# A change to a kernel

A Trainium2 kernel in raw Bass. Each change is traced through the code before it is run; then its result is given, and at the end why.

## The inputs

From the reference program:

~~~python
D_MODEL = 2048
BATCH = 1
SEQ = 256
DEPTH = 1
GRID_W = 64
CTX_LEN = 256
MIX_WIDTH = D_MODEL
DA_HEADS = 8
DA_QK_DIM = 64
DA_V_DIM = 2 * DA_QK_DIM
DA_WIDTH = DA_HEADS * DA_V_DIM
NA_HEADS = 8
NA_HEAD_DIM = 128
NA_WIDTH = NA_HEADS * NA_HEAD_DIM
NA_WIN_ROWS = 8
NA_WIN_COLS = 16
Q_BLOCK = 128
ROPE_BASE = 10000.0
NORM_EPS = 1e-6
SUBLN_EPS = 1e-5
IN_COLS = 4 * DA_WIDTH + 4 * NA_WIDTH
NA_OFF = 4 * DA_WIDTH
CHUNK = 64
D_MIX = D_MODEL
D_CONV = D_MIX // 2
D_MLSTM = D_MIX - D_CONV
CONV_K = 3
M_HEADS = 8
M_HEAD_DIM = D_MLSTM // M_HEADS
D_IN = 3 * D_CONV + 4 * D_MLSTM + 2 * M_HEADS
PEER_HEADS = 8
N_KEYS = 128
N_EXPERTS = N_KEYS * N_KEYS
PEER_TOPK = 16
PEER_QDIM = 256
PEER_HALF = PEER_QDIM // 2
PEER_BLOCK = 128
ALPHA = (2 * DEPTH) ** 0.25
BETA = (8 * DEPTH) ** -0.25
LN_EPS = 1e-5
_drawn_inputs = setup_inputs
def setup_inputs(seed=0):
    out = dict(first_inputs(seed))
    for name, value in second_inputs(seed + 1).items():
        if name != "x":
            out[name + "_2"] = value
    return out
def setup_inputs(seed=0):
    import zlib
    import numpy as np
    out = dict(_drawn_inputs(seed))
    spreads = {}
    factors = {'norm_g': 8.0,
     'b_mod': 3.572,
     'lam_q1': 8.0,
     'lam_k1': 8.0,
     'lam_q2': 3.851,
     'lam_k2': 8.0,
     'subln_g': 8.0,
     'rpb': 8.0,
     'ln_in_b_2': 4.67,
     'conv_b_2': 8.0,
     'mh_norm_g_2': 5.159,
     'ln1_b_2': 5.065,
     'ln2_b_2': 5.616}
    for name, (base, spread) in spreads.items():
        noise = np.random.default_rng([zlib.crc32(name.encode()), seed]).standard_normal(out[name].shape)
        drawn = base * np.exp(spread * noise) if base else spread * noise
        out[name] = __import__('jax').numpy.asarray(drawn.astype(out[name].dtype))
    for name, factor in factors.items():
        out[name] = (out[name] * factor).astype(out[name].dtype)
    return out
~~~

## The kernel

This version passes the check below. Parts that the changes do not touch are left out, as marked.

~~~python
import concourse.bass as bass
from concourse import mybir
from contextlib import ExitStack, contextmanager
T = 256
D = 2048
P = 128
KT = D // P
TT = T // P
WA = 1024
HEADS = 8
SLAB = 1024
LAMBDA_INIT = 0.2
# ... lines 13 to 19 left out
C_IDENT, C_ONES, C_TRI, C_IOTA = 0, 128, 256, 384
C_PERM, C_COS, C_SIN, C_NAMASK, C_EYE8 = 512, 640, 896, 1152, 1216
C_KEEP, C_ALL = 512, 1224
H_OFFSET = 212960
@contextmanager
def loop(eng, count, step=1):
    with eng.Fori(0, count // step) as i:
        yield i * step if step > 1 else i
def peer_block_kernel(nc, io):
    F, R = mybir.dt.float32, mybir.dt.float32r
# ... lines 30 to 32 left out
    X = mybir.AxisListType.X
    ds = bass.ds
# ... lines 35 to 38 left out
    def sem(name):
        used.append(nc.alloc_semaphore(name=name))
        return used[-1]
    def clear_last_stage(pool):
        for s in to_clear:
            pool.sem_clear(s)
    @contextmanager
    def stage():
        with nc.Block() as block:
            yield block
        for s in to_clear:
            nc.release_semaphore(s)
        to_clear[:] = used
        used.clear()
    with ctx:
# ... lines 54 to 65 left out
        def past(reg, n, scale=1):
            return n if reg is None else (reg if scale == 1 else reg * scale) + n
        def pairs(eng, before, body, items=2 * HEADS):
            before()
            step = 2 * items // HEADS
            with loop(eng, HEADS - 2, 2) as h:
                for e in range(step):
                    body(h, e)
            for e in range(items - step, items):
                body(None, e)
        def wait_multiplied(eng, reg, n):
            eng.wait_ge(multiplied, halves(reg, n) + 4)
# ... lines 78 to 98 left out
        def round_slab(act, reg, m):
            raw_wait(act, (reg, m))
            for x, half in enumerate(HALVES):
                act.wait_ge(multiplied, halves(reg, m) + (x + 1))
                act.activation(w_hi[m % 2][:, half], raw[:, m % NRAW, half], ACT.Copy).then_inc(hi_ready, 1)
# ... lines 104 to 124 left out
        def token_slab(pe, outs, reg, m, g, x_hi, x_lo):
            for k in range(2):
                pe.wait_ge(lo_ready, halves(reg, m) + (k + 1))
                c = slice(k * 512, (k + 1) * 512)
                kk = 2 * g + k
                for t, out in enumerate(outs):
                    tok = slice(t * P, (t + 1) * P)
                    last = mm3(pe, out, (x_hi[:, kk, tok], x_lo[:, kk, tok]),
                               (w_hi[m % 2][:, c], w_lo[m % 2][:, c]), kk == 0, kk == KT - 1)
                last.then_inc(multiplied, 1)
        PS = ctx.enter_context(nc.psum_tensor("PS", [P, 8, 512], F))
        cst = keep("cst", [P, C_KEEP])
        ident = cst[:, C_IDENT:C_IDENT + P]
# ... lines 138 to 203 left out
        def affine_act(act, b, y, g, z_tr, parted, from_act):
# ... lines 205 to 207 left out
            for k in range(2):
                kk = 2 * b + k
                i = act.activation(y[:, b % 4, k, :], PS[:, BANKS[b % 4], k * T:(k + 1) * T], ACT.Identity,
                                   bias=lnc[:, g + 1, kk:kk + 1], scale=lnc[:, g, kk:kk + 1])
# ... lines 212 to 284 left out
        h_buf = nc.alloc_sbuf_tensor_at("h_buf", [P, TT, D], F, offset=H_OFFSET)
        stats = keep("stats", [P, TT, 4, 6])
        gate_sum = h_buf[:, 0, :]
# ... lines 288 to 290 left out
        with ExitStack() as first:
            def buf(name, shape, dt=F, where=first):
                return where.enter_context(nc.sbuf_tensor(name, shape, dt))
# ... lines 294 to 302 left out
            o_b = buf("o_b", [P, TT, WA])
            ss = buf("ss", [P, 3, HEADS, TT])
            sub_g = buf("sub_g", [P, P])
            late = first.enter_context(ExitStack())
            x_at = nc.sbuf_base
            x_hi = buf("x_hi", [P, KT, 2 * T], R, late)
            x_lo = buf("x_lo", [P, KT, 2 * T], R, late)
            def opening(q_sb, k_sb, v_sb, g_sb, at, ph):
# ... lines 311 to 337 left out
                q_staged, k_staged, shuffled, rotated, turned, copied = (
# ... lines 339 to 360 left out
                with stage() as blk:
                    @blk.sync
                    def _(sp):
# ... lines 364 to 387 left out
                    def _(pool):
                        clear_last_stage(pool)
                        small_load(pool, bm[:, :], io["mod_cols"])
                        small_load(pool, lamv[:, :, :].rearrange("p a b -> p (a b)"), bcast(io["lam_in"]))
                        small_load(pool, csta[:, :], io["consts"][:, C_KEEP:C_ALL])
                        pool.wait_ge(key_lo, 2 * KT)
                        pool.memset(gate_sum, 0.0).then_inc(gate_zero, 1)
                        pool.wait_ge(gate_zero, 1)
                        pool.dma_start(gate_sum[0:1, :], io["gate_bias"]).then_inc(gate_bias, 16)
                        pool.wait_ge(mod_mm, N_MOD)
                        for i in range(N_GATE):
                            if i >= 4:
                                pool.wait_ge(gate_added, i - 3)
                            pool.dma_start(gate_slab(i), src_gate(i)).then_inc(gate_landed[i % 4], 16)
                    @blk.tensor
                    def _(pe):
# ... lines 404 to 468 left out
                        for part, nt in ((0, 4), (1, 2)):
                            for c in range(2):
                                m1 = m0 + 20 + 16 * part + 8 * c
# ... lines 472 to 478 left out
                                b0 = 4 * ((c + 1) % 2)
# ... lines 480 to 482 left out
                    def _(act):
# ... lines 484 to 504 left out
                        def key_round(k):
# ... lines 506 to 508 left out
                            for half in HALF_KEYS:
                                act.activation(w_hi[k % 2][:, half], wk_raw[:, k % 3, half], ACT.Copy).then_inc(key_hi, 1)
                        def row_copy(k):
# ... lines 512 to 514 left out
                            act.activation(srow[:, k % 2, :], PS[:, 6 + k % 2, 0:T], ACT.Copy).then_inc(row_out, 1)
                        def rounded(k):
                            act.wait_ge(affine, k + 1)
                            act.activation(x_hi[:, k, :], xT[:, k, :], ACT.Copy).then_inc(x_round, 1)
# ... lines 519 to 522 left out
                        for k in range(KT):
# ... lines 524 to 529 left out
                            if k == 3:
                                act.wait_ge(lam_asked, 1)
                                act.activation(lam[:, 2:4], lam[:, 0:2], ACT.Exp).then_inc(lam_given, 1)
                        def key_copy(n, at):
                            if n < KB:
                                act.wait_ge(key_done, n + 1)
                            else:
                                act.wait_ge(turned, turn_of(1, n - KB) + 1)
                            act.activation(k_sb[:, n, T:2 * T], PS[:, at, T:2 * T], ACT.Copy)
                            act.activation(staged_k[:, n % KB, :], PS[:, at, 0:T], ACT.Copy).then_inc(k_staged, 1)
# ... lines 540 to 542 left out
                        for n in range(HEADS):
# ... lines 544 to 548 left out
                            if n >= 4:
                                act.wait_ge(turned, turn_of(0, n - 4) + 1)
                            act.activation(staged_q[:, n % 4, :], PS[:, 6 + n % 2, 0:T], ACT.Copy).then_inc(q_staged, 1)
# ... lines 552 to 556 left out
                        for part, dst, nt in ((0, v_sb, 4), (1, g_sb, 2)):
                            for c in range(2):
                                m1 = m0 + 20 + 16 * part + 8 * c
                                for g in range(8):
                                    round_slab(act, None, m1 + g + 1)
                                wait_multiplied(act, None, m1 + 8)
# ... lines 563 to 565 left out
                                i.then_inc(copied, 1)
                    @blk.vector
                    def _(dve):
# ... lines 569 to 575 left out
                        dve.tensor_reduce(pick2[:, :], ident[:, 0:P:16].rearrange("p (j w) -> p w j", w=2), X, ALU.add).then_inc(picks_made, 1)
# ... lines 577 to 602 left out
                        def modulate(k):
# ... lines 604 to 611 left out
                            for w in range(2):
                                part = xT[:, k, w * T:(w + 1) * T]
                                i = dve.tensor_scalar(part, part, ab[:, k, w:w + 1], mk[:, k, 0, w:w + 1], ALU.mult, ALU.add)
                            i.then_inc(affine, 1)
                        def x_rest(k):
                            dve.wait_ge(x_round, k + 1)
                            dve.tensor_tensor(x_lo[:, k, :], xT[:, k, :], x_hi[:, k, :].bitcast(F), ALU.subtract).then_inc(x_split, 1)
                        def lambda_asked():
                            step(dve.tensor_tensor(lamp[:, :, :], lamv[:, 0:4:2, :], lamv[:, 1:4:2, :], ALU.mult))
                            dve.tensor_reduce(lam[:, 0:2], lamp[:, :, :], X, ALU.add).then_inc(lam_asked, 1)
# ... lines 622 to 645 left out
                        def rope(x):
                            is_key, n = TURNS[x]
                            src = staged_k[:, n % KB, :] if is_key else staged_q[:, n % 4, :]
                            dst = (k_sb if is_key else q_sb)[:, n, 0:T]
# ... lines 650 to 655 left out
                            dve.tensor_tensor(dst, roped[:, x % 2, 0, :], roped[:, x % 2, 1, :], ALU.add).then_inc(turned, 1)
                        dve.sem_inc(lo_ready, 2 * N_MOD)
# ... lines 658 to 677 left out
            def weigh_a(dve, step, g, mean, root):
                part = (1.0 - LAMBDA_INIT) ** 2
                if g == 0:
                    dve.tensor_scalar(ss[:, 1, :, :], ss[:, 0, :, :], 1.0 / P / part, 1e-5 / part, ALU.mult, ALU.add)\
                       .then_inc(mean, 1)
                if 1 <= g < 5:
                    g3 = o_b[:, (g - 1) // 2, (g - 1) % 2 * 512:((g - 1) % 2 + 1) * 512].rearrange("p (h c) -> p h c", c=P)
                    step(dve.tensor_tensor(g3, g3, sub_g[:, None, :].broadcast_to([P, 4, P]), ALU.mult))
                if g == 5:
                    dve.wait_ge(root, 1)
                    step(dve.reciprocal(ss[:, 2, :, :], ss[:, 0, :, :]))
                if 6 <= g < 6 + HEADS:
                    for t in range(TT):
                        at = slice((g - 6) * P, (g - 5) * P)
                        dve.scalar_tensor_tensor(o_a[:, t, at], o_a[:, t, at], ss[:, 2, g - 6, t:t + 1], o_b[:, t, at],
                                                 ALU.mult, ALU.mult)
            def mask_bias(dve, n):
                if n == 0:
                    dve.wait_ge(bias_in, 64)
                b = bias[:, n // HEADS, n % HEADS, :].rearrange("p (r c) -> p r c", c=64)
                dve.tensor_tensor(b, b, na_mask[:, None, :].broadcast_to([P, 4, 64]), ALU.add)
            def project(q_a, k_a, v_a, q_sb, k_sb, v_sb, g_sb, ph):
                m0 = base["b"]
                at_ = buf("at_a", [P, 2, 512], F, ph)
                atT = buf("atT_a", [P, 2, 512], F, ph)
                junk = buf("junk_a", [P, P], F, ph)
# ... lines 704 to 709 stand in the diff
                    sem("a_" + x) for x in ("scores", "mx", "nm", "exps", "recips", "recl", "attn", "attnT", "attnT_sb",
                                            "pv", "o_out", "o_squared", "sub_g_in"))
                ITEMS = 2 * HEADS
                SCORE_BANK, TURN_BANK, OUT_BANK = (4, 6), 2, 3
                def feats(e):
                    return slice(e // 2 * P, (e // 2 + 1) * P)
                with stage() as blk:
                    @blk.sync
                    def _(sp):
                        load_slabs(sp, src_b, m0, NRAW, N_WIN_B)
                        load_slabs(sp, src_out, base["out"], 0, NRAW)
                    @blk.gpsimd
                    def _(pool):
                        clear_last_stage(pool)
                        pool.dma_start(sub_g[:, :], bcast(io["subln_g"])).then_inc(sub_g_in, 16)
                        pool.wait_ge(pv, ITEMS)
                        for t in range(TT):
                            for r2 in range(2):
                                r = 2 * t + r2
                                pool.dma_start(bias[64 * r2:64 * r2 + 64, t, :, :],
# ... lines 730 to 732 left out
                        pool.memset(h_buf[:, 1, :], 0.0).then_inc(blank, 1)
                        pool.wait_ge(blank, 1)
                        for c in range(16):
                            pool.dma_start(g_blank[:, c, :], h_buf[:, 1, :]).then_inc(g_blanked, 16)
                    @blk.scalar
                    def _(act):
                        act.sem_inc(acc_free, 2)
                        act.preload_act_table(ACT.Exp)
                        def exponentials(e):
# ... lines 742 to 745 left out
                            for i in range(2):
                                act.activation(pr[:, t, i, :], PS[:, SCORE_BANK[t] + i, :], ACT.Exp, bias=sm[:, t, 2 + i:3 + i],
                                               scale=0.125, accum_out=sm[:, t, 4 + i:5 + i]).then_inc(exps, 1)
                        def turned(e):
                            act.wait_ge(attnT, e + 1)
                            if e >= 2:
                                act.wait_ge(pv, e - 1)
                            act.activation(atT[:, e % 2, :], PS[:, TURN_BANK, :], ACT.Copy).then_inc(attnT_sb, 1)
                        def square(e):
                            act.wait_ge(o_out, e + 1)
                            if e:
                                act.wait_ge(o_squared, e)
                            act.activation(junk[:, :], o_a[:, e % 2, feats(e)], ACT.Square,
                                           accum_out=ss[:, 0, e // 2, e % 2:e % 2 + 1]).then_inc(o_squared, 1)
                        exponentials(0)
                        for i in range(ITEMS):
                            dst, width = (q_sb, T) if i < HEADS else (k_sb, 2 * T)
                            round_slab(act, None, m0 + 2 * i + 1)
                            if i:
                                turned(i - 1)
                            if i + 1 < ITEMS:
                                exponentials(i + 1)
                            round_slab(act, None, m0 + 2 * i + 2)
                            if i:
                                square(i - 1)
# ... lines 771 to 796 stand in the diff
                        def maxima(e):
                            t = e % 2
                            dve.wait_ge(scores, e + 1)
                            dve.tensor_reduce(sm[:, t, 0:2], PS[:, SCORE_BANK[t]:SCORE_BANK[t] + 2, :], X, ALU.max).then_inc(mx, 1)
                            dve.wait_ge(mx, e + 1)
                            dve.tensor_scalar(sm[:, t, 2:4], sm[:, t, 0:2], -0.125, None, ALU.mult).then_inc(nm, 1)
                        def weigh(e):
                            t = e % 2
                            dve.wait_ge(exps, 2 * e + 2)
                            dve.reciprocal(rc[:, e % 4, :], sm[:, t, 4:6]).then_inc(recips, 1)
                            dve.wait_ge(recips, e + 1)
                            dve.scalar_tensor_tensor(sm[:, t, 8:9], rc[:, e % 4, 1:2], lam[:, 7:8], sm[:, t, 4:5],
                                                     ALU.mult, ALU.mult).then_inc(recl, 1)
                            dve.wait_ge(recl, e + 1)
                            if e >= 2:
                                dve.wait_ge(attnT, e - 1)
                            dve.scalar_tensor_tensor(at_[:, t, :], pr[:, t, 1, :], sm[:, t, 8:9], pr[:, t, 0, :],
                                                     ALU.mult, ALU.add).then_inc(attn, 1)
                        def head_out(e):
                            dve.wait_ge(pv, e + 1)
                            dve.tensor_scalar(o_a[:, e % 2, feats(e)], PS[:, OUT_BANK, 0:P], rc[:, e % 4, 0:1], None, ALU.mult)\
                               .then_inc(o_out, 1)
                        maxima(0)
                        weigh(0)
                        for i in range(ITEMS):
                            split_slab(dve, None, m0 + 2 * i + 1)
                            if i + 1 < ITEMS:
                                maxima(i + 1)
                            split_slab(dve, None, m0 + 2 * i + 2)
                            if i:
# ... lines 827 to 843 stand in the diff
                            t = e % 2
                            if e >= 2:
                                pe.wait_ge(exps, 2 * (e - 2) + 2)
                            for i in range(2):
                                r = slice(64 * i, 64 * i + 64)
                                last = pe.matmul(PS[:, SCORE_BANK[t] + i, :], q_a[r, e // 2, t * P:(t + 1) * P], k_a[r, e // 2, :],
                                                 start=True, stop=True)
                            last.then_inc(scores, 1)
                        def turn(e):
                            pe.wait_ge(attn, e + 1)
                            if e:
                                pe.wait_ge(attnT_sb, e)
                            for c in range(4):
                                last = pe.transpose(PS[:, TURN_BANK, c * P:(c + 1) * P], at_[:, e % 2, c * P:(c + 1) * P], ident)
                            last.then_inc(attnT, 1)
                        def product(e):
                            pe.wait_ge(attnT_sb, e + 1)
                            if e:
                                pe.wait_ge(o_out, e)
                            for c in range(4):
                                last = pe.matmul(PS[:, OUT_BANK, 0:P], atT[:, e % 2, c * P:(c + 1) * P], v_a[:, c, feats(e)],
                                                 start=(c == 0), stop=(c == 3))
                            last.then_inc(pv, 1)
                        score(0)
                        score(1)
                        for i in range(ITEMS):
                            cols = slice(0, T) if i < HEADS else slice(0, 2 * T)
                            pe.wait_ge(acc_free, i + 1)
                            feature_slab(pe, PS[:, i % 2, cols], None, m0 + 2 * i, 0, x_hi, x_lo, cols)
                            if i:
                                product(i - 1)
                            feature_slab(pe, PS[:, i % 2, cols], None, m0 + 2 * i + 1, 1, x_hi, x_lo, cols)
# ... lines 876 to 1008 stand in the diff
                k_a = buf("k_a", [P, HEADS, 2 * T], F, ph)
                v_a = buf("v_a", [P, 4, WA], F, ph)
                with ExitStack() as ph2:
                    opening(q_a, k_a, v_a, o_b, q_at, ph2)
                q_b = buf("q_b", [P, HEADS, T], F, ph)
                k_b = buf("k_b", [P, HEADS, 2 * T], F, ph)
                v_b = nc.alloc_sbuf_tensor_at("v_b", [P, 4, WA], F, offset=q_at)
                bias = nc.alloc_sbuf_tensor_at("bias", [P, TT, HEADS, T], F, offset=q_at + 4 * WA * 4)
                gate_b = nc.alloc_sbuf_tensor_at("gate_b", [P, D], F, offset=q_at + (4 * WA + TT * HEADS * T) * 4)
                bias_in, blank = sem("bias_in"), sem("blank")
# ... lines 1019 to 1027 stand in the diff
                oc_lo = buf("oc_lo", [P, KT, T], R, ph)
                final_g = buf("final_g_b", [P, D], F, ph)
                xb = buf("xb", [P, TT, D], F, ph)
                tmp = buf("tmp1", [P, TT, 512], F, ph)
                junk = buf("junk1", [P, 512], F, ph)
                msq = buf("msq", [P, TT, 5], F, ph)
                tr, rnd, cp, ob_gated, xin, gated, resid, squared, asked, given, weighted, scaled, first_tile, padded = (
                    sem(x + "_1") for x in ("tr", "rnd", "cp", "ob_gated", "xin", "gated", "resid",
                                            "squared", "asked", "given", "weighted", "scaled", "first_tile", "padded"))
                m0 = base["out"]
                with stage() as blk:
                    @blk.sync
                    def _(sp):
                        load_slabs(sp, src_out, base["out"], NRAW, N_OUT)
                        load_slabs(sp, src_in2, base["in2"], 0, NRAW)
                    @blk.gpsimd
                    def _(pool):
                        clear_last_stage(pool)
                        pool.dma_start(xb[:, :, :], x_tok).then_inc(xin, 16)
                        pool.dma_start(final_g[:, :], bcast(io["final_g"])).then_inc(xin, 16)
                        pool.dma_start(lnc[:, :, :].rearrange("p a b -> p (a b)"), io["ln_cols"]).then_inc(xin, 16)
                        pool.wait_ge(g_blanked, 256)
                        pool.memset(msq[:, :, 4:5], 1e-6 * D).then_inc(padded, 1)
                    @blk.tensor
                    def _(pe):
                        both = [o_a, o_b]
                        def turn(b):
# ... lines 1055 to 1057 left out
                            for k in range(2):
                                for t in range(TT):
                                    kk = 2 * b + k
                                    src = both[kk // 8][:, t, (kk % 8) * P:(kk % 8 + 1) * P]
                                    last = pe.transpose(PS[:, b % 4, (2 * k + t) * P:(2 * k + t + 1) * P], src, ident)
# ... lines 1063 to 1065 left out
                        for c in range(4):
                            if c >= 2:
                                pe.wait_ge(gated, c - 1)
                            outs = [PS[:, 4 + 2 * (c % 2) + t, :] for t in range(TT)]
# ... lines 1070 to 1077 left out
                    def _(act):
                        def turned(b):
                            act.wait_ge(tr, b + 1)
                            act.activation(oc_hi[:, 2 * b:2 * b + 2, :], PS[:, b % 4, :].rearrange("p (k t) -> p k t", k=2),
                                           ACT.Copy).then_inc(rnd, 1)
                        for b in range(4):
                            turned(b)
                        def square(c, t, before):
                            act.wait_ge(resid, before + t + 1)
                            act.wait_ge(squared, before + t)
                            act.activation(junk[:, :], xb[:, t, c * 512:(c + 1) * 512], ACT.Square,
                                           accum_out=msq[:, t, c:c + 1]).then_inc(squared, 1)
                        def root(t):
                            act.wait_ge(asked, t + 1)
                            act.activation(mv[:, t, 3:4], mv[:, t, 2:3], ACT.Sqrt).then_inc(given, 1)
# ... lines 1093 to 1111 left out
                    def _(dve):
                        step = chain(dve, "dve_out1")
                        def turned(b):
# ... lines 1115 to 1118 left out
                        for t in range(TT):
                            turned(t)
                            dve.tensor_tensor(o_b[:, t, :], o_b[:, t, :], g_late[:, t, :], ALU.mult).then_inc(ob_gated, 1)
# ... lines 1122 to 1142 left out
                        for i in range(N_OUT - 1):
# ... lines 1144 to 1153 left out
                            if c >= 0 and i % 8 == 1:
                                wait_multiplied(dve, None, m0 + 8 * c + 8)
                                gate(c, tiles)
                                dve.sem_inc(gated, 1)
# ... lines 1158 to 1213 left out
        ss = buf2("ss2", [P, 2, 3, P])
# ... lines 1215 to 1226 left out
        (z_tr, from_act, from_dve, head_hi, parted, par_in, wg_round, wg_split, gates_done, zeroed, acc_free, vo_free) = (
            sem(x + "_2") for x in ("z_tr", "from_act", "from_dve", "head_hi", "parted", "par_in", "wg_round", "wg_split",
                                    "gates_done", "zeroed", "acc_free", "vo_free"))
# ... lines 1230 to 1238 left out
        m0 = base["in2"]
        mc = m0 + 64
        mo = base["out2"]
        scale = float(P) ** -0.5
        FINISH = list(range(9, 16)) + list(range(20, 29))
        OUT2 = [(c, g) for c in range(3) for g in range(4)] + [(c, g) for c in range(3) for g in range(4, 8)] + [(3, g) for g in range(8)]
        with stage() as blk:
            @blk.sync
            def _(sp):
                load_slabs(sp, src_in2, base["in2"], NRAW, N_WIN2)
                load_slabs(sp, src_out2, base["out2"], 0, NRAW)
                load_slabs(sp, src_out2, base["out2"], NRAW, N_OUT2)
                load_slabs(sp, src_wq, base["wq"], 0, NRAW)
            @blk.gpsimd
            def _(pool):
# ... lines 1254 to 1274 left out
            def _(pe):
# ... lines 1276 to 1320 left out
                def score(e):
                    w = e % 2
                    if e == 0:
                        pe.wait_ge(vo_free, 4)
                    if e >= 2:
                        pe.wait_ge(wts, e - 1)
                    q, k = q2[:, e, :], k2[:, e, :]
                    pe.matmul(PS[:, w, 0:T], k[:, 0:P], q, start=True, stop=True)
                    pe.matmul(PS[:, w, T:T + P], k[:, P:T], q[:, P:T], start=True, stop=True)
                    pe.matmul(PS[:, 2 + w, 0:T], cst[0:HEADS, C_ONES:C_ONES + P], neg[:, e, :],
                              start=True, stop=True).then_inc(scores, 1)
# ... lines 1332 to 1380 left out
            def _(act):
# ... lines 1382 to 1490 left out
                def root(t):
# ... lines 1492 to 1500 left out
            def _(dve):
# ... lines 1502 to 1682 left out
        GB = 2
# ... lines 1684 to 1705 left out
        with ExitStack() as ph:
# ... lines 1707 to 1729 left out
            tk, sh, g_exp, g_ready, scattered, acc_free = (
# ... lines 1731 to 1737 left out
            part = pick[:, GB:2 * GB, :].rearrange("p a (b t) -> p (a b) t", b=2)
# ... lines 1739 to 1770 left out
            with stage() as blk:
                @blk.sync
                def _(sp):
# ... lines 1774 to 1790 left out
                def _(pool):
# ... lines 1792 to 1836 left out
                def _(pe):
# ... lines 1838 to 1842 left out
                    def score(reg, n):
                        pe.wait_ge(q_free, n + 3 if reg is None else reg + (n + 3))
                        pe.wait_ge(s_free, n + 1 if reg is None else reg + (n + 1))
                        for t in range(TT):
                            last = pe.matmul(PS[:, 4 + n % 2, t * N_KEYS:(t + 1) * N_KEYS], qp[:, n % 2, t * P:(t + 1) * P],
                                             keys[:, n if reg is None else reg + n, :], start=True, stop=True)
                        last.then_inc(s_done, 1)
# ... lines 1850 to 1928 left out
                def _(act):
# ... lines 1930 to 2020 left out
                def _(dve):
# ... lines 2022 to 2053 left out
                    def square(t, half):
                        return eq[:, t, half, :].rearrange("p (k a) -> p k a", k=TOPK)
# ... lines 2056 to 2303 left out
~~~

## The check

Each version is built for the chip and then run in the instruction-level simulator with its race detector on. The run must end, and the outputs must be finite and agree with the reference within bounds. A version can fail by a data race, a semaphore race, a deadlock, NaN or inf, wrong values, a read of memory that it has not written, or a refusal by the build. The simulator fills memory that was never written with NaN and refuses most reads of bytes that still belong to an earlier tile. The race detector takes semaphore waits and drains, with what follows from them, as order. Queue order serves between TensorE's matmuls and transposes, except in the row-tile case below; on another engine it does not order a compute instruction's write after an earlier compute instruction's read, whatever the distance. It also counts as data races, when nothing orders them, two engines on one PSUM bank and 32-partition quadrant, reads included; two matmuls from different row tiles of one tiling mode into one bank and quadrant; and two Pool instructions in which different Q7 cores both read or both write the same 16 partitions, the cores being counted from each operand's start partition. A wait on an engine's compute instruction covers its earlier compute instructions. Most reads of SBUF or PSUM bytes last written under another tensor's name are refused, padding included.

## Change 1, to the kernel above

~~~diff
--- before.py
+++ after.py
@@ -704,6 +704,13 @@
                 sm = buf("sm_a", [P, 2, 12], F, ph)
                 rc = buf("rc_a", [P, 4, 2], F, ph)
                 pr = h_buf[:, 1, :].rearrange("p (t i c) -> p t i c", t=2, i=2)
+                sc = h_buf[:, 0, 0:1024].rearrange("p (t c) -> p t c", t=2)
+                scT = h_buf[:, 0, 1024:2048].rearrange("p (t c) -> p t c", t=2)
+                sm_b = buf("sm_b", [P, 4, 4], F, ph)
+                b_scores, b_biased, b_mx, b_exps, b_recips, b_turned, b_turned_sb, b_pv, b_out = (
+                    sem("b_" + x) for x in ("scores", "biased", "mx", "exps", "recips", "turned", "turned_sb", "pv", "out"))
+                B_SCORE, B_TURN, B_OUT = 6, 2, 3
+                b_scale = float(P) ** -0.5
                 acc_free, copied, mean, root, gate_mm, gate_out = (
                     sem(x) for x in ("acc_free_b", "copied_b", "mean_b", "root_b", "gate_mm", "gate_out"))
                 (scores, mx, nm, exps, recips, recl, attn, attnT, attnT_sb, pv, o_out, o_squared, sub_g_in) = (
@@ -771,26 +778,63 @@
                             wait_multiplied(act, None, m0 + 2 * i + 2)
                             act.activation(dst[:, i % HEADS, :], PS[:, i % 2, 0:width], ACT.Copy).then_inc(acc_free, 1)
                         turned(ITEMS - 1)
-                        for part, dst, nt in ((2, v_sb, 4), (3, g_sb, 2)):
-                            for c in range(2):
-                                m1 = m0 + 16 * part + 8 * c
-                                for g in range(8):
-                                    round_slab(act, None, m1 + g + 1)
-                                    if (part, c, g) == (2, 0, 1):
-                                        square(ITEMS - 1)
-                                    if (part, c, g) == (2, 0, 4):
-                                        act.wait_ge(mean, 1)
-                                        act.activation(ss[:, 0, :, :], ss[:, 1, :, :], ACT.Sqrt).then_inc(root, 1)
-                                    gq = (8 * c + g) // 2 - 1
-                                    if part == 3 and g % 2 == 0 and 0 <= gq < 4:
-                                        act.wait_ge(gate_mm, gq + 1)
-                                        act.activation(gate_b[:, gq * 512:(gq + 1) * 512], PS[:, 6 + gq % 2, :], ACT.Copy)\
-                                           .then_inc(gate_out, 1)
-                                wait_multiplied(act, None, m1 + 8)
-                                for t in range(nt):
-                                    i = act.activation(dst[:, t, c * 512:(c + 1) * 512], PS[:, 4 * ((c + 1) % 2) + t, :],
-                                                       ACT.Copy if part == 2 else ACT.Silu)
-                                i.then_inc(copied, 1)
+                        def exponential_b(e):
+                            t = e % 2
+                            act.wait_ge(b_mx, e + 1)
+                            act.activation(sc[:, t, :], sc[:, t, :], ACT.Exp, bias=sm_b[:, e % 4, 0:1],
+                                           accum_out=sm_b[:, e % 4, 1:2]).then_inc(b_exps, 1)
+                        def turned_b(e):
+                            act.wait_ge(b_turned, e + 1)
+                            if e >= 2:
+                                act.wait_ge(b_pv, e - 1)
+                            act.activation(scT[:, e % 2, :], PS[:, B_TURN, :], ACT.Copy).then_inc(b_turned_sb, 1)
+                        def head_out_b(e):
+                            act.wait_ge(b_pv, e + 1)
+                            act.wait_ge(b_recips, e + 1)
+                            act.activation(o_b[:, e % 2, feats(e)], PS[:, B_OUT, 0:P], ACT.Copy, scale=sm_b[:, e % 4, 2:3]).then_inc(b_out, 1)
+                        for c in range(2):
+                            m1 = m0 + 32 + 8 * c
+                            for g in range(8):
+                                round_slab(act, None, m1 + g + 1)
+                                if (c, g) == (0, 1):
+                                    square(ITEMS - 1)
+                                if (c, g) == (0, 2):
+                                    act.wait_ge(mean, 1)
+                                    act.activation(ss[:, 0, :, :], ss[:, 1, :, :], ACT.Sqrt).then_inc(root, 1)
+                                gq = g - 4
+                                if c == 0 and gq >= 0:
+                                    act.wait_ge(gate_mm, gq + 1)
+                                    act.activation(gate_b[:, gq * 512:(gq + 1) * 512], PS[:, gq % 2, :], ACT.Copy).then_inc(gate_out, 1)
+                                if (c, g) == (1, 7):
+                                    act.preload_act_table(ACT.Exp)
+                                    exponential_b(0)
+                            wait_multiplied(act, None, m1 + 8)
+                            for t in range(4):
+                                i = act.activation(v_sb[:, t, c * 512:(c + 1) * 512], PS[:, 4 * ((c + 1) % 2) + t, :], ACT.Copy)
+                            i.then_inc(copied, 1)
+                        for i in range(ITEMS):
+                            round_slab(act, None, m0 + 48 + i + 1)
+                            if i:
+                                turned_b(i - 1)
+                            if i + 1 < ITEMS:
+                                exponential_b(i + 1)
+                            else:
+                                act.preload_act_table(ACT.Silu)
+                            if i >= 2:
+                                head_out_b(i - 2)
+                            if i == 8:
+                                for t in range(2):
+                                    act.activation(g_sb[:, t, 0:512], PS[:, 4 + t, :], ACT.Copy).then_inc(copied, 1)
+                            if i == ITEMS - 1:
+                                act.wait_ge(copied, 4)
+                                for t in range(2):
+                                    act.activation(g_sb[:, t, 0:512], g_sb[:, t, 0:512], ACT.Silu)
+                        wait_multiplied(act, None, m0 + 64)
+                        turned_b(ITEMS - 1)
+                        for t in range(2):
+                            act.activation(g_sb[:, t, 512:1024], PS[:, t, :], ACT.Silu)
+                        head_out_b(ITEMS - 2)
+                        head_out_b(ITEMS - 1)
                     @blk.vector
                     def _(dve):
                         step = chain(dve, "dve_b")
@@ -827,17 +871,40 @@
                                 head_out(i - 1)
                             if i + 1 < ITEMS:
                                 weigh(i + 1)
+                        def add_bias(e):
+                            t = e % 2
+                            dve.wait_ge(b_scores, e + 1)
+                            if e >= 2:
+                                dve.wait_ge(b_turned, e - 1)
+                            dve.scalar_tensor_tensor(sc[:, t, 0:T], PS[:, B_SCORE + t, 0:T], b_scale, bias[:, t, e // 2, :],
+                                                     ALU.mult, ALU.add)
+                            dve.tensor_scalar(sc[:, t, T:2 * T], PS[:, B_SCORE + t, T:2 * T], b_scale, None, ALU.mult).then_inc(b_biased, 1)
+                            dve.wait_ge(b_biased, e + 1)
+                            if e >= 4:
+                                dve.wait_ge(b_out, e - 3)
+                            dve.tensor_reduce(sm_b[:, e % 4, 0:1], sc[:, t, :], X, ALU.max, negate=True).then_inc(b_mx, 1)
+                        def reciprocal_b(e):
+                            dve.wait_ge(b_exps, e + 1)
+                            dve.reciprocal(sm_b[:, e % 4, 2:3], sm_b[:, e % 4, 1:2]).then_inc(b_recips, 1)
                         for g in range(32):
                             split_slab(dve, None, m0 + 32 + g + 1)
                             if g == 0:
                                 head_out(ITEMS - 1)
-                            if g == 2:
                                 dve.wait_ge(o_squared, ITEMS)
+                            if g == 1:
                                 dve.wait_ge(sub_g_in, 16)
-                            if g >= 2:
-                                weigh_a(dve, step, g - 2, mean, root)
-                            if 8 <= g < 8 + 2 * HEADS:
-                                mask_bias(dve, g - 8)
+                            if g < 16:
+                                weigh_a(dve, step, g, mean, root)
+                            if 4 <= g < 12:
+                                mask_bias(dve, 2 * g - 8)
+                                mask_bias(dve, 2 * g - 7)
+                            if g == 14:
+                                dve.wait_ge(gate_mm, 4)
+                            if g >= 14:
+                                if g - 14 < ITEMS:
+                                    add_bias(g - 14)
+                            if g >= 16:
+                                reciprocal_b(g - 16)
                     @blk.tensor
                     def _(pe):
                         def score(e):
@@ -876,133 +943,63 @@
                             turn(i)
                             if i + 2 < ITEMS:
                                 score(i + 2)
-                        for part, nt in ((2, 4), (3, 2)):
-                            for c in range(2):
-                                m1 = m0 + 16 * part + 8 * c
-                                if part == 2 and c == 1:
-                                    pe.wait_ge(acc_free, 18)
-                                    pe.wait_ge(o_out, ITEMS)
-                                if part == 3:
-                                    pe.wait_ge(copied, c + 1)
-                                b0 = 4 * ((c + 1) % 2)
-                                for g in range(8):
-                                    token_slab(pe, [PS[:, b0 + t, :] for t in range(nt)], None, m1 + g, g, x_hi, x_lo)
-                                    if (part, c, g) == (2, 0, 0):
-                                        product(ITEMS - 1)
-                                    if (part, c) == (3, 0) and g % 2:
-                                        gq = g // 2
-                                        if gq >= 2:
-                                            pe.wait_ge(gate_out, gq - 1)
-                                        pe.matmul(PS[:, 6 + gq % 2, :], cst[:, C_ONES:C_ONES + P],
-                                                  gate_sum[:, gq * 512:(gq + 1) * 512], start=True, stop=True).then_inc(gate_mm, 1)
-            def attend_b(q_sb, k_sb, v_sb, g_sb, bias, ph):
-                qs = nc.alloc_sbuf_tensor_at("qs_b", [P, 2, T], F, offset=x_at)
-                sc, at_, atT = (nc.alloc_sbuf_tensor_at(x, [P, 2, 512], F, offset=x_at + (2 * i + 1) * 2048)
-                                for i, x in enumerate(("sc_b", "at_b", "atT_b")))
-                sm = buf("sm_b", [P, 2, 4], F, ph)
-                names = ("head_in", "scores", "biased", "mx", "exps", "recips", "attnT", "attnT_sb", "pv", "o_out")
-                head_in, scores, biased, mx, exps, recips, attnT, attnT_sb, pv, o_out = (
-                    sem("b_" + x) for x in names)
-                scale = float(P) ** -0.5
-                with stage() as blk:
-                    @blk.gpsimd
-                    def _(pool):
-                        clear_last_stage(pool)
-                        def stage_head(reg, n):
-                            pool.tensor_copy(qs[:, n % 2, :], q_sb[:, past(reg, n), :]).then_inc(head_in, 1)
-                        pool.sem_inc(head_in, 1)
-                        stage_head(None, 1)
-                        with loop(pool, HEADS - 2, 2) as h:
-                            for n in range(2, 4):
-                                pool.wait_ge(scores, h * 2 + 2 * (n - 1))
-                                stage_head(h, n)
-                    @blk.tensor
-                    def _(pe):
-                        def score(reg, e):
-                            w, t = e // 2 % 2, e % 2
-                            first_head = reg is None and e < 2
-                            if t == 0 and not first_head:
-                                pe.wait_ge(head_in, past(reg, e // 2 + 1))
+                        def score_b(e):
+                            t = e % 2
                             if e >= 2:
-                                pe.wait_ge(biased, past(reg, e - 1, 2))
-                            q = q_sb if first_head else qs
-                            pe.matmul(PS[:, t, :], q[:, w, t * P:(t + 1) * P], k_sb[:, past(reg, e // 2), :],
-                                      start=True, stop=True).then_inc(scores, 1)
-                        def start():
-                            pe.sem_inc(o_out, 2)
-                            score(None, 0)
-                            score(None, 1)
-                        def item(reg, e):
-                            t = e % 2
-                            pe.wait_ge(exps, past(reg, e + 1, 2))
+                                pe.wait_ge(b_biased, e - 1)
+                            pe.matmul(PS[:, B_SCORE + t, :], q_sb[:, e // 2, t * P:(t + 1) * P], k_sb[:, e // 2, :],
+                                      start=True, stop=True).then_inc(b_scores, 1)
+                        def turn_b(e):
+                            pe.wait_ge(b_exps, e + 1)
+                            if e:
+                                pe.wait_ge(b_turned_sb, e)
                             for c in range(4):
-                                last = pe.transpose(PS[:, 4 + t, c * P:(c + 1) * P], at_[:, t, c * P:(c + 1) * P], ident)
-                            last.then_inc(attnT, 1)
-                            if reg is not None or e + 2 < 2 * HEADS:
-                                score(reg, e + 2)
-                            pe.wait_ge(attnT_sb, past(reg, e + 1, 2))
-                            pe.wait_ge(o_out, past(reg, e + 1, 2))
+                                last = pe.transpose(PS[:, B_TURN, c * P:(c + 1) * P], sc[:, e % 2, c * P:(c + 1) * P], ident)
+                            last.then_inc(b_turned, 1)
+                        def product_b(e):
+                            pe.wait_ge(b_turned_sb, e + 1)
+                            if e:
+                                pe.wait_ge(b_out, e)
                             for c in range(4):
-                                head = e // 2 * P
-                                feats = slice(head, head + P) if reg is None else ds(reg * P + head, P)
-                                last = pe.matmul(PS[:, 6 + t, 0:P], atT[:, t, c * P:(c + 1) * P], v_sb[:, c, feats],
+                                last = pe.matmul(PS[:, B_OUT, 0:P], scT[:, e % 2, c * P:(c + 1) * P], v_sb[:, c, feats(e)],
                                                  start=(c == 0), stop=(c == 3))
-                            last.then_inc(pv, 1)
-                        pairs(pe, start, item)
-                    @blk.vector
-                    def _(dve):
-                        def add_bias(reg, e):
-                            t = e % 2
-                            dve.wait_ge(scores, past(reg, e + 1, 2))
-                            dve.scalar_tensor_tensor(sc[:, t, 0:T], PS[:, t, 0:T], scale, bias[:, t, past(reg, e // 2), :],
-                                                     ALU.mult, ALU.add)
-                            dve.tensor_scalar(sc[:, t, T:2 * T], PS[:, t, T:2 * T], scale, None, ALU.mult).then_inc(biased, 1)
-                            dve.wait_ge(biased, past(reg, e + 1, 2))
-                            dve.tensor_reduce(sm[:, t, 0:1], sc[:, t, :], X, ALU.max, negate=True).then_inc(mx, 1)
-                        def item(reg, e):
-                            t = e % 2
-                            dve.wait_ge(exps, past(reg, e + 1, 2))
-                            dve.wait_ge(o_out, past(reg, e + 1, 2))
-                            dve.reciprocal(sm[:, t, 2:3], sm[:, t, 1:2]).then_inc(recips, 1)
-                            if reg is not None or e + 2 < 2 * HEADS:
-                                add_bias(reg, e + 2)
-                        def start():
-                            add_bias(None, 0)
-                            add_bias(None, 1)
-                        pairs(dve, start, item)
-                    @blk.scalar
-                    def _(act):
-                        act.preload_act_table(ACT.Exp)
-                        def exponential(reg, e):
-                            t = e % 2
-                            act.wait_ge(mx, past(reg, e + 1, 2))
-                            act.activation(at_[:, t, :], sc[:, t, :], ACT.Exp, bias=sm[:, t, 0:1],
-                                           accum_out=sm[:, t, 1:2]).then_inc(exps, 1)
-                        def head_out(reg, e):
-                            t = e % 2
-                            act.wait_ge(pv, past(reg, e + 1, 2))
-                            act.wait_ge(recips, past(reg, e + 1, 2))
-                            head = e // 2 * P
-                            feats = slice(head, head + P) if reg is None else ds(reg * P + head, P)
-                            act.activation(o_b[:, t, feats], PS[:, 6 + t, 0:P], ACT.Copy,
-                                           scale=sm[:, t, 2:3]).then_inc(o_out, 1)
-                        def item(reg, e):
-                            t = e % 2
-                            act.wait_ge(attnT, past(reg, e + 1, 2))
-                            act.activation(atT[:, t, :], PS[:, 4 + t, :], ACT.Copy).then_inc(attnT_sb, 1)
-                            if e:
-                                head_out(reg, e - 1)
-                            if reg is not None or e + 1 < 2 * HEADS:
-                                exponential(reg, e + 1)
-                        exponential(None, 0)
-                        for e in range(2):
-                            item(None, e)
-                        with loop(act, HEADS - 2, 2) as h:
-                            for e in range(2, 6):
-                                item(h, e)
-                        for e in range(2 * HEADS - 2, 2 * HEADS):
-                            item(None, e)
-                        head_out(None, 2 * HEADS - 1)
+                            last.then_inc(b_pv, 1)
+                        for c in range(2):
+                            m1 = m0 + 32 + 8 * c
+                            if c == 1:
+                                pe.wait_ge(gate_out, 4)
+                                pe.wait_ge(o_out, ITEMS)
+                            b0 = 4 * ((c + 1) % 2)
+                            for g in range(8):
+                                token_slab(pe, [PS[:, b0 + t, :] for t in range(4)], None, m1 + g, g, x_hi, x_lo)
+                                if (c, g) == (0, 0):
+                                    product(ITEMS - 1)
+                                gq = g - 3
+                                if c == 0 and 0 <= gq < 4:
+                                    if gq < 2:
+                                        pe.wait_ge(acc_free, 18)
+                                    else:
+                                        pe.wait_ge(gate_out, gq - 1)
+                                    pe.matmul(PS[:, gq % 2, :], cst[:, C_ONES:C_ONES + P],
+                                              gate_sum[:, gq * 512:(gq + 1) * 512], start=True, stop=True).then_inc(gate_mm, 1)
+                                if c == 1 and g >= 5 and g < 7:
+                                    if g == 5:
+                                        pe.wait_ge(copied, 1)
+                                    score_b(g - 5)
+                        for i in range(ITEMS):
+                            c, g = i // 8, i % 8
+                            if i == 8:
+                                pe.wait_ge(copied, 2)
+                            outs = [PS[:, (4, 0)[c] + t, :] for t in range(2)]
+                            token_slab(pe, outs, None, m0 + 48 + i, g, x_hi, x_lo)
+                            if i == 0:
+                                pe.wait_ge(copied, 2)
+                            if i:
+                                product_b(i - 1)
+                            turn_b(i)
+                            if i + 2 < ITEMS:
+                                score_b(i + 2)
+                        product_b(ITEMS - 1)
             with ExitStack() as ph:
                 q_at = nc.sbuf_base
                 q_a = buf("q_a", [P, HEADS, T], F, ph)
@@ -1019,9 +1016,6 @@
                 g_late = nc.alloc_sbuf_tensor_at("g_b", [P, TT, WA], F, offset=nc.sbuf_base)
                 with ExitStack() as ph2:
                     project(q_a, k_a, v_a, q_b, k_b, v_b, g_late, ph2)
-                with ExitStack() as ph2:
-                    buf("rest_b", [P, TT * WA], F, ph2)
-                    attend_b(q_b, k_b, v_b, g_late, bias, ph2)
             late.close()
             with ExitStack() as ph:
                 oc_hi = buf("oc_hi", [P, KT, T], R, ph)
~~~

### Trace

1. Hunks in order.
 - Setup: views `sc`, `scT` in `h_buf[:, 0]`, new `sm_b` [P,4,4], nine `b_` semaphores, banks 6/7, 2 and 3.
 - ACT: v projection, gate copies from banks 0/1, branch-b exponentials, `turned_b`, `head_out_b`, staged Silu.
 - DVE: `weigh_a` two trips earlier, `mask_bias` two per trip, `add_bias`, `reciprocal_b`.
 - PE: gate products during v slabs g=3..6, `score_b` from slab m0+45 on, `turn_b`, `product_b` from slab m0+48 on; `attend_b` goes.
 - Caller: `rest_b` and the `attend_b` stage go.

2. Does `sc` overwrite `gate_sum` too early? Both lie in `h_buf[:, 0]`. PE reads `gate_sum` in four matmuls, each `.then_inc(gate_mm, 1)`. DVE at g=14 does `dve.wait_ge(gate_mm, 4)` before the first `add_bias`. ACT waits `gate_mm` 4 at (0,7), before any `scT` write. `pr` and the Pool memset use `h_buf[:, 1]`. Same tensor name, no overlap. Closed.

3. Gate products in banks 0/1. gq=0 and 1 wait `acc_free` 18, which is 2 plus 16 copies, so both accumulator banks are drained. gq=2 waits `gate_out` 1, gq=3 waits 2. ACT copies gq at g=gq+4; PE issues it after slab m1+gq+3. ACT at g has first rounded m1+g+1, which by the slot reuse of `w_hi[m % 2]` needs slab m1+g-1, the one preceding that matmul. No cycle. PE then waits `gate_out` 4 and `o_out` 16 before c=1 writes banks 0..3; bank 2 was released by `attnT_sb` 16 in `product(15)`. `start=True` clears only its own bank, as the Trainium skill's PSUM page states, so the open sums in banks 4..7 survive.

4. `gate_b` now precedes the v copies. With `q_at` as origin: q_a 0..8K, k_a 8..24K, v_a 24..40K; v_b 0..16K, bias 16..32K, gate_b 32..40K. `gate_mm` 1 follows `product(15)` on PE, the last reader of v_a, and q_a/k_a were read earlier. Closed.

5. DVE's early waits. At g=0: split m0+33, `head_out(15)` waits `pv` 16 (PE after slab m0+32, already split), then `o_squared` 16. ACT reaches `square(15)` after rounding m0+34, needing only m0+32 multiplied. Then `mean` goes up, and ACT at (0,2) rounds m0+35, needing m0+33, already split. `root` arrives before DVE g=5. `sub_g_in` is waited at g=1, the first reader of `sub_g`. No deadlock.

6. Does `add_bias(0)` read `bias` unordered after `mask_bias` on the same queue? The Trainium skill's Vector page says the DRAIN does not make a same-engine read safe. `mask_bias` runs at g=4..11 with n=0..15, all covered. `score_b(0)` follows PE's slab m0+45, whose `lo_ready` comes from DVE's split at g=12. So `b_scores` 1 implies every mask is finished.

7. First b scores. Banks 6/7 held v c=0; PE waits `copied` 1 at g=5. q_sb and k_sb are covered by `acc_free` 18. DVE g=14 splits m0+47, then waits `b_scores` 1. ACT (1,7) rounds m0+48, then waits `b_mx` 1, which depends only on that. Then `wait_multiplied(m0+48)` needs slab m0+47, already split. `copied` 2 follows; PE waits it at i=0 before `turn_b(0)` uses bank 2 and before any product reads v_sb.

8. Middle trip i. PE `product_b(i-1)` needs `b_turned_sb` i and `b_out` i-1. ACT trip i does `turned_b(i-1)`, `exponential_b(i+1)`, `head_out_b(i-2)`. The exponential needs `b_mx` i+2 from DVE g=15+i; that needs `b_scores` i+2 and `b_turned` i (both PE trip i-1), and `b_out` i-2 (ACT trip i-1). `b_recips` i-1 comes from g=14+i. For i=5: `b_mx` 7, `b_scores` 7, `b_turned` 5, `b_out` 3, `b_recips` 4. Every edge points back to work already issued.

9. Slot reuse. `sc[t]`: `add_bias(e)` waits `b_turned` e-1, so `turn_b(e-2)` is done. `scT`: `turned_b(e)` waits `b_pv` e-1. Score banks: `score_b(e)` waits `b_biased` e-1, set by the second PSUM read. Turn bank: `b_turned_sb` e. Output bank: `b_out` e. `sm_b[e % 4]`: column 0 waits `b_out` e-3; column 1 is rewritten after `b_mx` e+1, and `reciprocal_b(e-4)` stood earlier on DVE at g=e+12; column 2 follows the same `b_out` wait. Inside `add_bias` the max waits `b_biased` e+1. Closed.

10. Does `head_out_b(0)` overwrite the `o_b` gate that `weigh_a` needs? The last read is at DVE g=13. `head_out_b(0)` waits `b_recips` 1, from DVE g=16. A wait on an engine's compute instruction covers its earlier compute instructions. The lines g=1..4 are chained by `step`.

11. Does `g_sb` hit live scratch? `g_late` starts at `nc.sbuf_base`, 2*1024*4 = 8192 bytes, exactly over `at_a` (4096) and `atT_a` (4096). `sm_b` comes after `junk_a`, `sm_a` and `rc_a`, past 8192. The a-branch readers ended with `attnT` 16 and `pv` 16, both reached by ACT (`turned(15)`, `square(15)` through `o_out` 16). At i=8 ACT has rounded m0+57, implying slab m0+55 is multiplied, so banks 4/5 are final. Copies raise `copied` to 3 and 4; the in-place Silu waits 4. Exp is last used at i=14; after the Silu preload only Copy and Silu follow.

12. Last trip. ACT rounds m0+64 (needs m0+62), DVE g=31 splits it. PE i=15: slab m0+63, `product_b(14)` needs `b_out` 14 from ACT `head_out_b(13)`, then `turn_b(15)`. ACT waits slab m0+63, `turned_b(15)`, Silu from banks 0/1, `head_out_b(14)` gives `b_out` 15, PE `product_b(15)`, `head_out_b(15)`. `reciprocal_b` reaches 15 at g=31. Ends.

13. Removed stage. It held no semaphore the out stage uses; `g_blanked` already survived one more clear. The out stage now clears the `b_` semaphores after the block. Its `x_at` scratch is unused now. Growth is only 64 bytes for `sm_b`. The new operands are legal: one PSUM input per DVE op, fp32 transposes, 512 columns per bank.

14. Weighing. No fault was found. The riskiest new access is `sc` over `gate_sum`, closed by `dve.wait_ge(gate_mm, 4)`; next is the `bias` read, closed through `b_scores` and `lo_ready`. What remains is unseen semaphore totals and hidden helper lines. The forecast is that this version passes.

Verdict before the run: it passes the check (chance of passing: 86 in 100).

### Result

The version passed the check.

## Why change 1 passed

A near version deadlocked:

~~~text
DeadlockException: Deadlock detected!
simulate(): machine quiescent with 35 timeline(s) still parked — deadlock:
  core 0 I-16744: parked on SemWait { wait: SyncWait { sync_type: semaphore, id: 105, ant_name: Some("lo_ready"), wait_mode: sem_ge_reg, wait_value: None, wait_reg: Some("SP_tmp_3613") }, receive_overhead_ns: 0 }
  core 0 I-4193: parked on SemWait { wait: SyncWait { sync_type: semaphore, id: 165, ant_name: Some("b_mx"), wait_mode: sem_ge_imm, wait_value: Some(3), wait_reg: None }, receive_overhead_ns: 8 }
[cut]
~~~

From that version to this one:

~~~diff
--- before.py
+++ after.py
@@ -707,5 +707,5 @@
                 sc = h_buf[:, 0, 0:1024].rearrange("p (t c) -> p t c", t=2)
                 scT = h_buf[:, 0, 1024:2048].rearrange("p (t c) -> p t c", t=2)
-                sm_b = buf("sm_b", [P, 2, 4], F, ph)
+                sm_b = buf("sm_b", [P, 4, 4], F, ph)
                 b_scores, b_biased, b_mx, b_exps, b_recips, b_turned, b_turned_sb, b_pv, b_out = (
                     sem("b_" + x) for x in ("scores", "biased", "mx", "exps", "recips", "turned", "turned_sb", "pv", "out"))
@@ -782,6 +782,6 @@
                             t = e % 2
                             act.wait_ge(b_mx, e + 1)
-                            act.activation(sc[:, t, :], sc[:, t, :], ACT.Exp, bias=sm_b[:, t, 0:1],
-                                           accum_out=sm_b[:, t, 1:2]).then_inc(b_exps, 1)
+                            act.activation(sc[:, t, :], sc[:, t, :], ACT.Exp, bias=sm_b[:, e % 4, 0:1],
+                                           accum_out=sm_b[:, e % 4, 1:2]).then_inc(b_exps, 1)
                         def turned_b(e):
                             act.wait_ge(b_turned, e + 1)
@@ -792,5 +792,5 @@
                             act.wait_ge(b_pv, e + 1)
                             act.wait_ge(b_recips, e + 1)
-                            act.activation(o_b[:, e % 2, feats(e)], PS[:, B_OUT, 0:P], ACT.Copy, scale=sm_b[:, e % 2, 2:3]).then_inc(b_out, 1)
+                            act.activation(o_b[:, e % 2, feats(e)], PS[:, B_OUT, 0:P], ACT.Copy, scale=sm_b[:, e % 4, 2:3]).then_inc(b_out, 1)
                         for c in range(2):
                             m1 = m0 + 32 + 8 * c
@@ -881,10 +881,10 @@
                             dve.tensor_scalar(sc[:, t, T:2 * T], PS[:, B_SCORE + t, T:2 * T], b_scale, None, ALU.mult).then_inc(b_biased, 1)
                             dve.wait_ge(b_biased, e + 1)
-                            if e >= 2:
-                                dve.wait_ge(b_out, e - 1)
-                            dve.tensor_reduce(sm_b[:, t, 0:1], sc[:, t, :], X, ALU.max, negate=True).then_inc(b_mx, 1)
+                            if e >= 4:
+                                dve.wait_ge(b_out, e - 3)
+                            dve.tensor_reduce(sm_b[:, e % 4, 0:1], sc[:, t, :], X, ALU.max, negate=True).then_inc(b_mx, 1)
                         def reciprocal_b(e):
                             dve.wait_ge(b_exps, e + 1)
-                            dve.reciprocal(sm_b[:, e % 2, 2:3], sm_b[:, e % 2, 1:2]).then_inc(b_recips, 1)
+                            dve.reciprocal(sm_b[:, e % 4, 2:3], sm_b[:, e % 4, 1:2]).then_inc(b_recips, 1)
                         for g in range(32):
                             split_slab(dve, None, m0 + 32 + g + 1)
~~~

The place that could most easily break is the reuse of `sm_b` against ACT's order within a trip. In trip i, ACT issues `exponential_b(i + 1)` before `head_out_b(i - 2)`. So `exponential_b(e)` stands in trip e-1, and the `b_out` count available by then is e-3, from `head_out_b(e - 4)` in trip e-2.

The near version had two slots and `dve.wait_ge(b_out, e - 1)`. At e=2, DVE waits for `b_out` 1, which comes from `head_out_b(0)` in ACT trip 2. In trip 1, ACT stands at `exponential_b(2)`, waiting for `b_mx` 3, and that increment comes after DVE's wait. The message shows I-4193 parked on `b_mx` 3. The parked `lo_ready` wait is likely downstream, since DVE stops splitting slabs.

This version has four slots and `dve.wait_ge(b_out, e - 3)`. Its first such wait, at e=4, needs `head_out_b(0)` in trip 2, ahead of `exponential_b(4)` in trip 3. Four slots also make the looser wait safe: the tile `add_bias(e)` overwrites belongs to item e-4, whose output `b_out` e-3 covers. The rule is ordinary in-order issue on ACT and DVE, read from the code. The parked `b_mx` 3 in the message fits the cycle; DVE's own wait for `b_out` is not among the printed lines.

On a chip. No chip run of this version is shown, and a pass in the simulator leaves that open.

The trace in hindsight. The forecast was right. Step 8 decided it, and step 9 closed the four-slot reuse. Step 8 overstates with "Every edge points back to work already issued": `product_b(i-1)` in PE trip i waits for `b_turned_sb` i and `b_out` i-1, both raised in ACT trip i. The order is still acyclic, because ACT's part needs only PE trip i-1. Step 14 ranked `sc` over `gate_sum` as the riskiest place, while the near run failed at the `b_out` wait. The remark in step 13 that `g_blanked` "already survived one more clear" holds: the passing kernel before the change cleared the project stage's semaphores in `attend_b` and still waited for `g_blanked` 256 in the out stage, although the line that allocates it is left out. The pass settles in the simulator the doubt step 14 kept about unseen semaphore totals and helper lines.

To carry over. When attention work is interleaved on in-order queues, compare each slot-reuse wait with the trip in which the other engine issues the releasing instruction, and check that the slot count is deep enough to let that wait be loosened.
